# Two-layer trunk: attention, spatial gating, convolution and routed mixture of experts

A Trainium2 kernel in raw Bass, and a series of changes to it. Each change is traced through the code, then its result is given.

Two layers run on one core, each with a mixing stage followed by sixteen routed experts taken in eight pairs. The sync queue streams weights through an eight-unit ring that `landed` and `used` govern, and the tensor engine multiplies into eight PSUM banks. Routing on the vector engine gives each token a slot, `gather` collects tokens through one-hot `pick` matrices, and `combine` with `add_back` returns the weighted results to `acc`. The scalar engine does activations and evacuations, while Pool applies norm gains and shifts from `ln_par` into `h`. Counting semaphores order everything, and if `fullest` exceeds 64 slots each of the four engines that branch runs further rounds.

## The inputs

The reference program's inputs, by name, type and shape:

~~~text
x: float32 [1, 256, 1024]
ln_in_g: float32 [1024]
ln_in_b: float32 [1024]
w_in: float32 [2, 1024, 2560]
w_out: float32 [2, 1024, 1024]
sg_ln_g: float32 [2, 256]
sg_ln_b: float32 [2, 256]
sg_w: float32 [2, 4, 128, 128]
sg_b: float32 [2, 4, 128]
conv_w: float32 [2, 31, 256]
conv_b: float32 [2, 256]
conv_ln_g: float32 [2, 256]
conv_ln_b: float32 [2, 256]
ln_mix_g: float32 [2, 1024]
ln_mix_b: float32 [2, 1024]
w_router: float32 [1024, 16]
router_bias: float32 [16]
w_gate: float32 [2, 16, 1024, 512]
w_up: float32 [2, 16, 1024, 512]
w_down: float32 [2, 16, 512, 1024]
ln_ffn_g: float32 [2, 1024]
ln_ffn_b: float32 [2, 1024]
~~~

## The kernel

This version passes the check below. Parts that the changes do not touch are left out, as marked.

~~~python
import math
from contextlib import ExitStack
import numpy as np
import concourse.bass as bass
from concourse import mybir
ALU = mybir.AluOpType
ACT = mybir.ActivationFunctionType
AX_X = mybir.AxisListType.X
F32 = mybir.dt.float32
BF16 = mybir.dt.bfloat16
I32 = mybir.dt.int32
F32R = mybir.dt.float32r
P = 128
SEQ = 256
TB = SEQ // P
D = 1024
KC = D // P
DEPTH = 2
HD = 64
HEADS = 8
ATT = HEADS * HD
SG = 256
GROUPS = 4
CV = 256
CB = CV // P
TAPS = 31
PAD = TAPS - 1
EXPERTS = 16
EGROUPS = 4
PER_GROUP = EXPERTS // EGROUPS
DE = 512
FC = DE // P
PAIRS = EXPERTS // 2
SLOTS = 64
ROUNDS = SEQ // SLOTS
EPS = 1e-5
NEG = -1e30
ALPHA = (2.0 * DEPTH) ** 0.25
SCALE = HD ** -0.5
BANK = 512
STRIP = 32
UNIT = 4096
RING = 8
SLABS = 5 + 2
PAIR_UNITS = 6
LAYER_UNITS = SLABS + PAIR_UNITS * PAIRS
SLAB_COLS = [2048, 0, 512, 1536, 1024]
GROUP = 4
TURNS = GROUP * PAIR_UNITS // RING
ITERS = PAIRS // GROUP
assert GROUP * PAIR_UNITS % RING == 0
KEEP_START, KEEP_MIX, KEEP_ROUTER, KEEP_SLOTS = 18, 6, 18, 6
TR_ACT, TR_DVE = 2 * TB, 2 * TB
T_COS, T_SIN, T_IOTA, T_TIE, T_ID, T_FOLD, T_BEFORE, T_MASK = 0, 64, 128, 192, 208, 336, 352, 480
T_COLS = T_MASK + 256
OUT_CHUNKS = [4, 5, 6, 7, 0, 1, 2, 3]
SPLITS = 4
LN_TILES = 4 * TB
COL_NORMS = 2 * DEPTH
def constants():
    t = np.zeros((P, T_COLS), np.float32)
    half = HD // 2
    inv = (10000.0 ** (-np.arange(half, dtype=np.float64) / half)).astype(np.float32)
    ang = np.arange(SEQ, dtype=np.float32)[:, None] * inv[None, :]
    for b in range(TB):
        t[:, T_COS + b * half:T_COS + (b + 1) * half] = np.cos(ang[b * P:(b + 1) * P].astype(np.float64))
# ... lines 67 to 75 left out
def trunk(nc, x, ln_in_g, ln_in_b, w_in, w_out, sg_ln_g, sg_ln_b, sg_w, sg_b, conv_w, conv_b,
          conv_ln_g, conv_ln_b, ln_mix_g, ln_mix_b, w_router, router_bias, w_gate, w_up, w_down,
          ln_ffn_g, ln_ffn_b, table, out):
    with ExitStack() as ctx:
        def sb(name, shape, dt=F32):
            return ctx.enter_context(nc.sbuf_tensor(name, [P] + shape, dt))
        def sem(name):
            return ctx.enter_context(nc.semaphore(name))
        bank = [ctx.enter_context(nc.psum_tensor(f"bank{i}", [P, BANK], F32)) for i in range(8)]
# ... lines 85 to 251 left out
        def moe_sems(name):
            return {k: sem(f"{name}_{k}") for k in (
                "pick", "pick_w", "gathered", "xe", "pick_t", "back", "slot_gate", "silu", "hid", "hid_t", "hidT",
                "down_half", "y_hi", "y_lo", "comb", "added", "stats", "renumber")}
# ... lines 256 to 265 left out
        def unit_at(n):
            return ring[:, n % RING, :]
        def wait_unit(pe, n):
            pe.wait_ge(landed[n % RING], 16 * (n // RING + 1))
        def bcast_row(ap1d, n):
            return ap1d.rearrange("(a n) -> a n", a=1).to_broadcast([P, n])
        block = ctx.enter_context(nc.Block())
        @block.sync
        def _(sp):
# ... lines 275 to 282 left out
            def load_setup():
                sp.dma_start(ln_par[:, 0, :], bcast_row(ln_in_g, D)).then_inc(par_in, 16)
                sp.dma_start(ln_par[:, 1, :], bcast_row(ln_in_b, D)).then_inc(par_in, 16)
                sp.dma_start(taps_rows[0:DEPTH * TAPS, :], conv_w.rearrange("l k c -> (l k) c")).then_inc(setup_in, 16)
                sp.dma_start(taps_rows[DEPTH * TAPS:, :], conv_b).then_inc(setup_in, 16)
                sp.dma_start(sgb_rows, sg_b.rearrange("l g t -> (l g) t")).then_inc(setup_in, 16)
                sp.dma_start(sgw_rows, sg_w.rearrange("l g t s -> t (l g) s")).then_inc(setup_in, 16)
            def load_small():
                sp.dma_start(orders, table[:, T_BEFORE:T_COLS]).then_inc(small_in, 16)
                sp.wait_ge(pool_const, 4)
                sp.dma_start(w_rt[:, :, 0:EXPERTS], w_router.rearrange("(p c) n -> p c n", c=KC)).then_inc(small_in, 16)
                sp.dma_start(r_bias[:, :], bcast_row(router_bias, EXPERTS)).then_inc(small_in, 16)
                for dst, g, s in ((sg_ln, sg_ln_g, sg_ln_b), (cv_ln, conv_ln_g, conv_ln_b)):
                    for i, src in enumerate((g, s)):
                        sp.dma_start(dst[:, :, i, :],
                                     src.rearrange("(a l) n -> a l n", a=1).to_broadcast([P, DEPTH, SG]))\
                          .then_inc(small_in, 16)
            def load_slab(l, i, n):
                if n >= RING:
                    sp.wait_ge(used, n - RING + 1)
                dst = unit_at(n).rearrange("p (c n) -> p c n", c=KC)
                if i < 5:
                    src = w_in[l].rearrange("(p c) n -> p c n", c=KC)[:, :, SLAB_COLS[i]:SLAB_COLS[i] + BANK]
                else:
                    src = w_out[l].rearrange("(c p) n -> p c n", p=P)[:, :, (i - 5) * BANK:(i - 4) * BANK]
                if n == 0:
                    sp.dma_start(dst[:, :, CV:], src[:, :, CV:]).then_inc(first_half_in, 16)
                    sp.dma_start(dst[:, :, 0:CV], src[:, :, 0:CV]).then_inc(landed[0], 16)
                else:
                    sp.dma_start(dst, src).then_inc(landed[n % RING], 16)
            def load_pairs(l, ps, pairs, rnd, it):
                for j in range(pairs):
                    first = it * (2 * GROUP) + 2 * j
                    for u in range(PAIR_UNITS):
                        k = PAIR_UNITS * j + u
                        turn = rnd * (ITERS * GROUP * PAIR_UNITS) + it * (GROUP * PAIR_UNITS)
                        sp.wait_ge(ps.used, turn + (ps.used0 + k - RING + 1))
                        half = u // 2 if u < 4 else u - 4
                        if u < 4:
                            w = (w_gate, w_up)[u % 2][l].rearrange("e (p c) n -> p e (c n)", c=KC)
                        else:
                            w = w_down[l].rearrange("e (p c) n -> p e (c n)", c=FC)
                        src = w[:, bass.ds(first, 2), half * 2048:(half + 1) * 2048]
                        at = (ps.unit0 + k) % RING
                        sp.dma_start(ring[:, at, :].rearrange("p (e n) -> p e n", e=2), src)\
                          .then_inc(ps.landed[at], 16)
            def load_ffn_rows(l):
                sp.wait_ge(h_ready, 2 * TB * (l + 1))
                sp.dma_start(ln_par[:, 0, :], bcast_row(ln_ffn_g[l], D)).then_inc(par_in, 16)
                sp.dma_start(ln_par[:, 1, :], bcast_row(ln_ffn_b[l], D)).then_inc(par_in, 16)
            for l in range(DEPTH):
                main, more = passes[l]
                for i in range(SLABS):
                    load_slab(l, i, l * LAYER_UNITS + i)
                    if l and i == 0:
                        load_ffn_rows(l - 1)
                    if l == 0 and i == 0:
                        load_setup()
                    if l == 0 and i == 1:
                        load_small()
                load_pairs(l, main, PAIRS, 0, 0)
                if l == DEPTH - 1:
                    load_ffn_rows(l)
                sp.wait_ge(routed, l + 1)
                n = sp.value_load(fullest[0:1, l:l + 1], min_val=0, max_val=SEQ)
                with sp.If(n > SLOTS):
                    sp.wait_ge(used, (l + 1) * LAYER_UNITS)
                    sp.sem_inc(more.used, RING)
                    with sp.Fori(0, ROUNDS - 1) as rnd:
                        with sp.Fori(0, ITERS) as it:
                            load_pairs(l, more, GROUP, rnd, it)
                    sp.wait_ge(more.used, RING + (ROUNDS - 1) * PAIRS * PAIR_UNITS)
            for b in range(TB):
                sp.wait_ge(result_ready, b + 1)
                sp.dma_start(out[0, b * P:(b + 1) * P, :], h[:, b, :]).then_inc(out_done, 16)
            sp.wait_ge(out_done, 16 * TB)
        @block.tensor
        def _(pe):
            def setup():
# ... lines 362 to 369 left out
                for n in range(DEPTH * GROUPS):
                    mm = pe.transpose(bank[6 + n // 4][:, (n % 4) * P:(n % 4 + 1) * P], sgw_rows[:, n, :], ident)
                    if n % 4 == 3:
                        mm.then_inc(setup_pe, 1)
            def keep_clock(at, n):
                for _ in range(n):
                    pe.matmul(bank[at][:, :], ones_bf[:, :], ones_bf[:, :].unsqueeze(1).to_broadcast([P, 4, P]),
                              start=True, stop=True)
            def turn(src, b):
                for half in range(2):
                    dst = bank[2 * b + half]
                    for c in range(4):
                        mm = pe.transpose(dst[:, c * P:(c + 1) * P], src[:, b, 4 * half + c::KC], ident)
                    mm.then_inc(tr_pe, 1)
            def shift_strips():
                for n in range(DEPTH):
                    for c in range(KC):
                        q = c % 4 * STRIP
                        mm = pe.matmul(bank[5][q:q + STRIP, n:n + 1], w_rt[:, c, :], col_par[:, 2 * n + 1, 1, c:c + 1],
                                       start=c < 4, stop=c >= 4)
                mm.then_inc(shift_pe, 1)
            def wait_xT(l, stage, b):
                pe.wait_ge(tr_act, TR_ACT * l + TB * (stage // 2) + b + 1)
                pe.wait_ge(tr_dve, TR_DVE * l + TB * (stage // 2) + b + 1)
# ... lines 394 to 416 left out
            def rows_slab(n, banks):
                for b in range(TB):
                    block_slab(n, b, bank[banks[b]])
            def experts(l, ps, pairs, rnd, it):
                s = ps.s
                pairs_before = rnd * PAIRS + it * GROUP
                groups_before = rnd * ITERS + it
                def nth(name, j, k=1, per=1):
                    pe.wait_ge(s[name], pairs_before * per + ((ps.pair0 + j) * per + k))
                def nth_group(name, g, k, per):
                    pe.wait_ge(s[name], groups_before * per + ((ps.pair0 // GROUP + g) * per + k))
                def landed_unit(k):
                    at = (ps.unit0 + k) % RING
                    turns = rnd * (ITERS * TURNS * 16) + it * (TURNS * 16)
                    pe.wait_ge(ps.landed[at], turns + 16 * ((ps.load0 + k) // RING + 1))
                    return ring[:, at, :]
                def gather(g, chunks):
                    for c in chunks:
                        if c >= 2:
                            nth_group("xe", g, c - 1, KC)
                        elif c == 0 and g:
                            nth("back", GROUP * g - 1)
                            nth("slot_gate", GROUP * g - 1)
                        for b in range(TB):
                            if c == 0:
                                nth_group("pick", g, b + 1, TB)
                            for part in (n_hi, n_lo):
                                mm = pe.matmul(bank[c % 2][:, :], part[:, b, c::KC], pick[:, b, :],
                                               start=b == 0 and part is n_hi, stop=b == TB - 1 and part is n_lo)
                        mm.then_inc(s["gathered"], 1)
                def turn_pick(j):
                    nth("pick_w", j)
                    for b in range(TB):
                        mm = pe.transpose(bank[j % 2][:, b * P:(b + 1) * P], pick_w[:, b, :], ident)
                    mm.then_inc(s["pick_t"], 1)
                def gate_up(j):
                    g, at = j // GROUP, (j % GROUP) * P
                    for u in range(4):
                        if j % GROUP == 0 and u == 2:
                            gather(g, range(4, KC))
                        w = landed_unit(PAIR_UNITS * j + u).rearrange("p (e c n) -> p e c n", e=2, c=4)
                        for c in range(4):
                            k = 4 * (u // 2) + c
                            if j % GROUP == 0 and u % 2 == 0:
                                nth_group("xe", g, k + 1, KC)
                            for e in range(2):
                                mm = pe.matmul(bank[2 + u % 2][e * SLOTS:(e + 1) * SLOTS, :],
                                               xe[:, k, at + e * SLOTS:at + (e + 1) * SLOTS], w[:, e, c, :],
                                               start=k == 0, stop=k == KC - 1)
                        mm.then_inc(ps.used, 1)
                def turn_hid(j):
                    nth("hid", j)
                    for c in range(FC):
                        mm = pe.transpose(bank[2][:, c * P:(c + 1) * P], hid[:, c::FC], ident)
                    mm.then_inc(s["hid_t"], 1)
                def down(j):
                    nth("hidT", j)
                    for u in range(2):
                        w = landed_unit(PAIR_UNITS * j + 4 + u).rearrange("p (e c n) -> p e c n", e=2, c=2)
                        for n in range(2):
# ... lines 477 to 483 left out
                            if u == 1 and n == 0:
                                mm.then_inc(s["down_half"], 1)
                        mm.then_inc(ps.used, 1)
                def combine(j, parts):
                    for k in parts:
                        n, b = k // 2, k % 2
                        if k == 0:
                            nth("back", j)
                        if b == 0:
                            nth("y_lo", j, n + 1, 2)
                        if k >= 2:
                            nth("added", j, k - 1, 4)
                        elif j:
                            nth("added", j - 1, k + 3, 4)
                        for part in (y_hi, y_lo):
                            mm = pe.matmul(bank[(7, 4)[k % 2]][:, :], back[:, b, :], part[:, n * BANK:(n + 1) * BANK],
                                           start=part is y_hi, stop=part is y_lo)
                        mm.then_inc(s["comb"], 1)
                fullest_here = None
                gather(0, range(0, 4))
                for j in range(pairs):
                    if ps.main and j == pairs - 1:
                        pe.wait_ge(routed, l + 1)
                        fullest_here = pe.value_load(fullest[0:1, l:l + 1], min_val=0, max_val=SEQ)
                    gate_up(j)
                    if j == 0:
                        turn_pick(0)
                        turn_hid(0)
                    else:
                        combine(j - 1, (0, 1))
                        turn_hid(j)
                        combine(j - 1, (2, 3))
                        turn_pick(j)
                    down(j)
                    if (j + 1) % GROUP == 0 and j + 1 < pairs:
                        gather((j + 1) // GROUP, range(0, 4))
                combine(pairs - 1, range(4))
                return fullest_here
            pe.wait_ge(pool_const, 4)
            keep_clock(5, KEEP_START)
            pe.wait_ge(table_in, 16)
            for l in range(DEPTH):
                u0 = l * LAYER_UNITS
                for b in range(TB):
                    pe.wait_ge(norm_ready, 2 * TB * l + b + 1)
                    turn(normal, b)
                wait_xT(l, 0, TB - 1)
                w = unit_at(u0).rearrange("p (c n) -> p c n", c=KC)
                for k in (2, 3, 0, 1):
                    if l == 0 and k == 2:
                        pe.wait_ge(first_half_in, 16)
                    elif k == (2, 0)[l == 0]:
                        wait_unit(pe, u0)
                    for c in range(KC):
                        mm = pe.matmul(bank[4 + k // 2][:, (k % 2) * SEQ:(k % 2 + 1) * SEQ],
                                       w[:, c, k * P:(k + 1) * P], xT[:, c, :], start=c == 0, stop=c == KC - 1)
                mm.then_inc(used, 1)
# ... lines 541 to 633 left out
                for b in range(TB):
                    for c in range(2 * KC - SPLITS, 2 * KC):
                        mm = product(l, c, b)
                    if b == 0:
                        mm.then_inc(proj_pe, 1)
                if l == 0:
                    pe.wait_ge(w_rt_scaled, DEPTH)
                for b in range(TB):
                    pe.wait_ge(norm_ready, 2 * TB * l + TB + b + 1)
                    turn(normal, b)
                    if b == 0 and l == 0:
                        shift_strips()
                    if b == 0:
                        keep_clock(2, KEEP_MIX)
                    wait_xT(l, 2, b)
                    for c in range(KC):
                        q = c % 4 * STRIP
                        mm = pe.matmul(bank[4 + 2 * b][q:q + STRIP, 0:P], w_rt_gain[:, l, c, :],
                                       xT[:, c, b * P:(b + 1) * P], start=c < 4, stop=c >= 4)
                    mm.then_inc(strips_pe, 1)
                for b in range(TB):
                    pe.wait_ge(strips_copied, TB * l + b + 1)
                    mm = pe.matmul(bank[5][:, 64 + b * EXPERTS:64 + (b + 1) * EXPERTS], part_logits[:, b, :], fold,
                                   start=True, stop=True)
                mm.then_inc(router_pe, 1)
                keep_clock(7, KEEP_ROUTER)
                pe.wait_ge(mask_ready, l + 1)
                pe.wait_ge(casts, 3)
                pe.matmul(bank[5][:, 0:16], before_bf[:, :], mask_row[:, 0, :], start=True, stop=True)
                pe.matmul(bank[5][:, 16:32], ones_bf[:, :], mask_row[:, 0, :], start=True, stop=False)
                pe.matmul(bank[5][:, 16:32], before_bf[:, :], mask_row[:, 1, :], start=False, stop=True)
                pe.matmul(bank[5][:, 32:48], ones_bf[:, :], mask_row[:, 0, :], start=True, stop=False)
                pe.matmul(bank[5][:, 32:48], ones_bf[:, :], mask_row[:, 1, :], start=False, stop=True)\
                  .then_inc(before_pe, 1)
                keep_clock(7, KEEP_SLOTS)
                main, more = passes[l]
                pe.wait_ge(n_hi_ready, TB * (l + 1))
                pe.wait_ge(n_lo_ready, TB * (l + 1))
                n = experts(l, main, PAIRS, 0, 0)
                with pe.If(n > SLOTS):
                    with pe.Fori(0, ROUNDS - 1) as rnd:
                        with pe.Fori(0, ITERS) as it:
                            experts(l, more, GROUP, rnd, it)
        @block.scalar
        def _(act):
            def next_params(gain, shift, free_after):
                act.wait_ge(h_ready, free_after)
                act.dma_start(ln_par[:, 0, :], bcast_row(gain, D)).then_inc(par_in, 16)
                act.dma_start(ln_par[:, 1, :], bcast_row(shift, D)).then_inc(par_in, 16)
            def scaled_columns(stage, norm, parts):
                for b, half in parts:
# ... lines 685 to 700 left out
            def half_turned(l, b):
                act.wait_ge(tr_pe, 4 * (3 * l + 2) + 2 * b + 1)
                act.activation(xT[:, 0:4, b * P:(b + 1) * P], bank[2 * b][:, :].rearrange("p (c t) -> p c t", c=4),
                               ACT.Copy).then_inc(tr_act, 1)
            def strips_out(l, b):
                act.wait_ge(strips_pe, TB * l + b + 1)
                act.activation(part_logits[:, b, :], bank[4 + 2 * b][:, 0:P], ACT.Identity,
                               bias=shift_logits[:, l:l + 1]).then_inc(strips_copied, 1)
# ... lines 709 to 715 left out
            def normal_high(l, b):
                act.wait_ge(norm_ready, 2 * TB * l + TB + b + 1)
                act.activation(n_hi[:, b, :], normal[:, b, :], ACT.Copy).then_inc(n_hi_ready, 1)
            def experts(l, ps, pairs, rnd, it):
                s = ps.s
                pairs_before = rnd * PAIRS + it * GROUP
                groups_before = rnd * ITERS + it
                units_before = pairs_before * PAIR_UNITS
                def nth(name, j, k=1, per=1):
                    act.wait_ge(s[name], pairs_before * per + ((ps.pair0 + j) * per + k))
                def tokens(g):
                    for c in range(KC):
                        act.wait_ge(s["gathered"], groups_before * KC + ((ps.pair0 // GROUP + g) * KC + c + 1))
                        act.activation(xe[:, c, :], bank[c % 2][:, :], ACT.Identity,
                                       scale=col_par[:, 2 * l + 1, 0, c:c + 1], bias=col_par[:, 2 * l + 1, 1, c:c + 1])\
                           .then_inc(s["xe"], 1)
                for j in range(pairs):
                    if j % GROUP == 0:
                        tokens(j // GROUP)
                    act.wait_ge(ps.used, units_before + (ps.used0 + PAIR_UNITS * j + 3))
                    act.activation(silu, bank[2][:, :], ACT.Silu).then_inc(s["silu"], 1)
                    nth("pick_t", j)
                    act.activation(unread, bank[j % 2][:, 0:SEQ], ACT.Copy, accum_out=slot_gate[:, j % 2:j % 2 + 1])\
                       .then_inc(s["slot_gate"], 1)
                    nth("slot_gate", j)
                    if ps.main and j == 0:
                        act.wait_ge(h_ready, 2 * TB * (l + 1))
                    for n in range(2):
                        if n == 0:
                            nth("down_half", j)
                        else:
                            act.wait_ge(ps.used, units_before + (ps.used0 + PAIR_UNITS * (j + 1)))
                        act.activation(y_hi[:, n * BANK:(n + 1) * BANK], bank[5 + n][:, :], ACT.Copy,
                                       scale=slot_gate[:, j % 2:j % 2 + 1]).then_inc(s["y_hi"], 1)
            act.preload_act_table(ACT.Identity)
            act.wait_ge(col_par_in, 16 * 6)
            for l in range(DEPTH):
                scaled_columns(3 * l, 2 * l, [(0, 0), (1, 0)])
                act.wait_ge(used, l * LAYER_UNITS + 1)
                act.activation(conv_sig, bank[5][:, :].rearrange("p (c t) -> p c t", c=CB), ACT.Sigmoid)\
                   .then_inc(sig_ready, 1)
                next_params(ln_mix_g[l], ln_mix_b[l], 2 * TB * l + TB)
                act.wait_ge(conv_ln_done, TB * (l + 1))
                act.activation(mix[:, :, ATT + SG:D], mix[:, :, ATT + SG:D], ACT.Silu).then_inc(conv_out, 1)
# ... lines 760 to 804 left out
                experts(l, main, PAIRS, 0, 0)
                act.wait_ge(routed, l + 1)
                n = act.value_load(fullest[0:1, l:l + 1], min_val=0, max_val=SEQ)
                with act.If(n > SLOTS):
# ... lines 809 to 812 left out
        def _(pool):
            norms = [0]
            def inverse_deviations(n):
                for _ in range(n):
                    i = norms[0]
                    norms[0] += 1
                    pool.wait_ge(ln_var, i + 1)
                    pool.tensor_tensor(rstd[:, i:i + 1], var_eps[:, i:i + 1], half_neg[:, :], ALU.pow)\
                        .then_inc(ln_rstd, 1)
            pool.memset(half_neg[:, :], -0.5).then_inc(pool_const, 1)
            pool.memset(ones_bf[:, :], 1.0).then_inc(pool_const, 1)
            pool.memset(glu[:, :, 0:PAD], 0.0).then_inc(pool_const, 1)
            pool.memset(w_rt[:, :, EXPERTS:STRIP], 0.0).then_inc(pool_const, 1)
            pool.wait_ge(pool_const, 4)
            inverse_deviations(TB)
            pool.wait_ge(setup_in, 16 * 4)
# ... lines 829 to 831 left out
            def gain_and_shift(b, first):
                pool.wait_ge(norm_ready, first + b + 1)
                pool.wait_ge(par_in, 32 * (first // TB + 1))
                pool.tensor_tensor(h[:, b, :], normal[:, b, :], ln_par[:, 0, :], ALU.mult).then_inc(gain_step, 1)
                products[0] += 1
                pool.wait_ge(gain_step, products[0])
                pool.tensor_tensor(h[:, b, :], h[:, b, :], ln_par[:, 1, :], ALU.add).then_inc(h_ready, 1)
            def rotate(l, i):
                for b in range(TB):
# ... lines 841 to 846 left out
            for l in range(DEPTH):
# ... lines 848 to 861 left out
                inverse_deviations(TB)
                pool.wait_ge(main_sems["pick"], TB * (ITERS * l + 1))
                for b in range(TB):
                    gain_and_shift(b, 2 * TB * l + TB)
                for b in range(TB):
                    pool.wait_ge(h_ready, 2 * TB * l + TB + b + 1)
                    pool.tensor_scalar(acc[:, b, :], h[:, b, :], ALPHA, 1.0, ALU.mult, ALU.mult).then_inc(acc_init, 1)
                inverse_deviations(TB)
        @block.vector
        def _(dve):
            steps = [0]
            def step(ins):
                steps[0] += 1
                ins.then_inc(dve_step, 1)
                dve.wait_ge(dve_step, steps[0])
# ... lines 877 to 884 left out
            def norm_variance(b, parts):
                i = norms[0]
                norms[0] += 1
                step(dve.bn_aggr(mv[:, b, :], stats[:, b, 0:parts, :]))
                dve.tensor_scalar(var_eps[:, i:i + 1], mv[:, b, 1:2], EPS, None, ALU.add).then_inc(ln_var, 1)
                return i
            def norm_apply(i, src, dst, b, gain, shift, signal):
# ... lines 892 to 896 left out
            def norm_center(i, src, b):
                dve.wait_ge(ln_rstd, i + 1)
                dve.tensor_scalar(normal[:, b, :], src, mv[:, b, 0:1], rstd[:, i:i + 1], ALU.subtract, ALU.mult)\
                   .then_inc(norm_ready, 1)
            def layer_norms(src, dst, gain, shift, width, signal):
                i = [norm_stats(src(b), b, width) for b in range(TB)]
                for b in range(TB):
                    norm_apply(i[b], src(b), dst(b), b, gain, shift, signal)
            def half_turned(l, b):
                dve.wait_ge(tr_pe, 4 * (3 * l + 2) + 2 * b + 2)
                dve.tensor_copy(xT[:, 4:8, b * P:(b + 1) * P], bank[2 * b + 1][:, :].rearrange("p (c t) -> p c t", c=4))\
                   .then_inc(tr_dve, 1)
# ... lines 909 to 916 left out
            def w_low(l, i):
                dve.wait_ge(w_hi_ready, 2 * KC * l + i + 1)
                w, c = w_split[i % SPLITS], OUT_CHUNKS[i % KC]
                dve.tensor_tensor(w[:, 1, :], unit_at(l * LAYER_UNITS + 5 + i // KC)[:, c * BANK:(c + 1) * BANK],
                                  w[:, 0, :].bitcast(F32), ALU.subtract).then_inc(w_lo_ready, 1)
# ... lines 922 to 936 left out
            def residual(l, b, n):
                half = h[:, b, n * BANK:(n + 1) * BANK]
                step(dve.scalar_tensor_tensor(out=half, in0=half, scalar=ALPHA, in1=bank[4 + 2 * b + n][:, :],
                                              op0=ALU.mult, op1=ALU.add))
                return dve.bn_stats(stats[:, b, n, :], half)
# ... lines 942 to 950 left out
            def routing(l):
                sc = score[:, :, :].rearrange("p b e -> p (b e)")
                bi = biased[:, :, :].rearrange("p b e -> p (b e)")
                se = sel[:, :, :].rearrange("p b e -> p (b e)")
                ra = rank[:, :, :].rearrange("p b e -> p (b e)")
                ex = rt_e[:, :, :].rearrange("p b e -> p (b e)")
                dve.wait_ge(router_exp, l + 1)
                step(dve.tensor_scalar(ex, ex, 1.0, None, ALU.add))
                step(dve.reciprocal(sc, ex))
                step(dve.tensor_tensor(biased[:, :, :], score[:, :, :],
                                       r_bias[:, :].unsqueeze(1).to_broadcast([P, TB, EXPERTS]), ALU.add))
                def ranks(v, n, m, dst):
                    them = v.rearrange("p (g j) -> p g j", j=m).unsqueeze(2).to_broadcast([P, n, m, m])
                    one = v.rearrange("p (g j) -> p g j", j=m).unsqueeze(3).to_broadcast([P, n, m, m])
                    c0 = cmp[:, 0, 0:n * m * m].rearrange("p (g i j) -> p g i j", i=m, j=m)
                    c1 = cmp[:, 1, 0:n * m * m].rearrange("p (g i j) -> p g i j", i=m, j=m)
                    dve.tensor_tensor(c0, them, one, ALU.is_gt)
                    step(dve.tensor_tensor(c1, them, one, ALU.is_equal))
                    step(dve.tensor_tensor(c1, c1, tie.unsqueeze(1).to_broadcast([P, n, m, m]), ALU.mult))
                    step(dve.tensor_tensor(c0, c0, c1, ALU.add))
                    step(dve.tensor_reduce(dst, c0, AX_X, ALU.add))
                ranks(bi, TB * EGROUPS, PER_GROUP, ra.rearrange("p (g j) -> p g j", j=PER_GROUP))
                dve.tensor_scalar(se, ra, 2.0, None, ALU.is_lt)
                step(dve.scalar_tensor_tensor(out=ex, in0=ra, scalar=2.0, in1=bi, op0=ALU.is_lt, op1=ALU.mult))
                step(dve.tensor_reduce(gsum[:, 0, :], ex.rearrange("p (g j) -> p g j", j=PER_GROUP), AX_X, ALU.add))
                ranks(gsum[:, 0, :], TB, EGROUPS, gsum[:, 1, :].rearrange("p (g j) -> p g j", j=EGROUPS))
                chosen = mask_row[:, :, :].rearrange("p b (g j) -> p (b g) j", j=PER_GROUP)
                dve.scalar_tensor_tensor(out=chosen, in0=gsum[:, 1, :].unsqueeze(2).to_broadcast([P, TB * EGROUPS, PER_GROUP]),
                                         scalar=1.0, in1=se.rearrange("p (g j) -> p g j", j=PER_GROUP),
                                         op0=ALU.is_lt, op1=ALU.mult).then_inc(mask_ready, 1)
                dve.wait_ge(mask_ready, l + 1)
                step(dve.tensor_tensor(ra, mask_row[:, :, :].rearrange("p b e -> p (b e)"), sc, ALU.mult))
                step(dve.tensor_reduce(wsum[:, 0, :], rank[:, :, :], AX_X, ALU.add))
                step(dve.reciprocal(wsum[:, 1, :], wsum[:, 0, :]))
                for b in range(TB):
                    dve.tensor_scalar(gate[:, b, :], rank[:, b, :], wsum[:, 1, b:b + 1], None, ALU.mult)
                dve.wait_ge(before_pe, l + 1)
                for b in range(TB):
                    dve.scalar_tensor_tensor(out=slot[:, b, :], in0=bank[5][:, b * 16:(b + 1) * 16], scalar=1.0,
                                             in1=mask_row[:, b, :], op0=ALU.add, op1=ALU.mult)
                dve.tensor_reduce(fullest[:, l:l + 1], bank[5][:, 32:48], AX_X, ALU.max).then_inc(routed, 1)
                dve.wait_ge(routed, l + 1)
            def normal_low(l, b):
                dve.wait_ge(n_hi_ready, TB * l + b + 1)
                dve.tensor_tensor(n_lo[:, b, :], normal[:, b, :], n_hi[:, b, :].bitcast(F32), ALU.subtract)\
                   .then_inc(n_lo_ready, 1)
            def experts(l, ps, pairs, rnd, it):
# ... lines 998 to 1000 left out
                units_before = pairs_before * PAIR_UNITS
                def nth(name, j, k=1, per=1):
                    dve.wait_ge(s[name], pairs_before * per + ((ps.pair0 + j) * per + k))
                def picks(g):
                    if ps.rounds > 1:
                        dve.wait_ge(s["renumber"], rnd + 1)
                    for b in range(TB):
                        nums = slot[:, b, bass.ds(it * (2 * GROUP) + 2 * GROUP * g, 2 * GROUP)]
                        dve.tensor_tensor(pick[:, b, :].rearrange("p (e s) -> p e s", s=SLOTS),
                                          iota.unsqueeze(1).to_broadcast([P, 2 * GROUP, SLOTS]),
                                          nums.unsqueeze(2).to_broadcast([P, 2 * GROUP, SLOTS]), ALU.is_equal)\
                           .then_inc(s["pick"], 1)
                def weighted_picks(j):
                    g, at = j // GROUP, (j % GROUP) * P
                    dve.wait_ge(s["pick"], groups_before * TB + ((ps.pair0 // GROUP + g) * TB + TB))
                    wts = gate[:, :, bass.ds(it * (2 * GROUP) + 2 * j, 2)]
                    dve.tensor_tensor(pick_w.rearrange("p b (e s) -> p b e s", e=2),
                                      pick[:, :, at:at + P].bitcast(F32).rearrange("p b (e s) -> p b e s", e=2),
                                      wts.unsqueeze(3).to_broadcast([P, TB, 2, SLOTS]), ALU.mult).then_inc(s["pick_w"], 1)
                def add_back(j, parts):
                    for k in parts:
                        n, b = k // 2, k % 2
                        nth("comb", j, k + 1, 4)
                        a = acc[:, b, n * BANK:(n + 1) * BANK]
                        dve.tensor_tensor(a, a, bank[(7, 4)[k % 2]][:, :], ALU.add).then_inc(s["added"], 1)
                def sum_stats(j, parts):
                    for k in parts:
                        n, b = k // 2, k % 2
                        nth("added", j, k + 1, 4)
                        dve.bn_stats(stats[:, b, n, :], acc[:, b, n * BANK:(n + 1) * BANK]).then_inc(s["stats"], 1)
                picks(0)
                weighted_picks(0)
                fullest_here = dve.value_load(fullest[0:1, l:l + 1], min_val=0, max_val=SEQ) if ps.main else None
                for j in range(pairs):
                    nth("silu", j)
                    dve.wait_ge(ps.used, units_before + (ps.used0 + PAIR_UNITS * j + 4))
                    dve.tensor_tensor(hid, silu, bank[3][:, :], ALU.mult).then_inc(s["hid"], 1)
                    if ps.main and j == 1:
                        dve.wait_ge(acc_init, TB * (l + 1))
                    if j:
                        add_back(j - 1, (0, 1))
                    nth("hid_t", j)
                    dve.tensor_copy(hidT, bank[2][:, :].rearrange("p (c s) -> p c s", c=FC)).then_inc(s["hidT"], 1)
                    if j:
                        add_back(j - 1, (2, 3))
                    nth("slot_gate", j)
                    dve.tensor_scalar(back[:, :, :], bank[j % 2][:, 0:SEQ].rearrange("p (b t) -> p b t", b=TB), 0.0, None,
                                      ALU.is_gt).then_inc(s["back"], 1)
                    if j + 1 < pairs:
                        if (j + 1) % GROUP == 0:
                            picks((j + 1) // GROUP)
                        weighted_picks(j + 1)
                    for n in range(2):
                        nth("y_hi", j, n + 1, 2)
                        half = slice(n * BANK, (n + 1) * BANK)
                        dve.scalar_tensor_tensor(out=y_lo[:, half], in0=bank[5 + n][:, :],
                                                 scalar=slot_gate[:, j % 2:j % 2 + 1], in1=y_hi[:, half].bitcast(F32),
                                                 op0=ALU.mult, op1=ALU.subtract).then_inc(s["y_lo"], 1)
                for parts in ((0, 1), (2, 3)):
                    add_back(pairs - 1, parts)
                    sum_stats(pairs - 1, parts)
                dve.wait_ge(s["stats"], 4 * (rnd * ITERS + it + (l + 1 if ps.main else 1)))
                return fullest_here
            x_norm = []
            for b in range(TB):
                dve.wait_ge(x_in[b], 16)
                x_norm.append(norm_stats(h[:, b, :], b, D))
            for b in range(TB):
                norm_center(x_norm[b], h[:, b, :], b)
            dve.wait_ge(col_par_in, 16 * 6)
            for l in range(DEPTH):
                scaled_columns(3 * l, 2 * l)
                if l == 0:
                    dve.wait_ge(setup_pe, DEPTH + 1)
                    nt = DEPTH * TAPS + DEPTH
# ... lines 1076 to 1080 left out
                    dve.wait_ge(setup_copied, 1)
                    dve.wait_ge(pool_const, 4)
                dve.wait_ge(sig_ready, l + 1)
                dve.tensor_tensor(glu[:, :, PAD:PAD + SEQ], bank[4][:, :].rearrange("p (c t) -> p c t", c=CB),
                                  conv_sig, ALU.mult).then_inc(glu_ready, 1)
                dve.wait_ge(glu_ready, l + 1)
                dve.wait_ge(h_ready, 2 * TB * l + TB)
                for k in range(TAPS):
                    for cb in range(CB):
# ... lines 1090 to 1120 left out
                for qb in range(TB):
# ... lines 1122 to 1130 left out
                    step(ins)
                    dve.tensor_scalar(neg_max[:, qb, :], row_max[:, qb, :], -SCALE, None, ALU.mult).then_inc(max_ready, 1)
                over_sums(l, 0, 0, HEADS)
                dve.wait_ge(spatial_pe, l + 1)
# ... lines 1135 to 1155 left out
                for b in range(TB):
                    if b == 0:
                        dve.wait_ge(proj_pe, l + 1)
                    else:
                        dve.wait_ge(chunk_used, 2 * KC * (l + 1))
                    step(residual(l, b, 1))
                    i = norm_variance(b, 2)
                    if b == TB - 1:
                        half_turned(l, 0)
                    norm_center(i, h[:, b, :], b)
                normal_low(l, 0)
                half_turned(l, 1)
                normal_low(l, 1)
                routing(l)
                main, more = passes[l]
                n = experts(l, main, PAIRS, 0, 0)
                with dve.If(n > SLOTS):
                    with dve.Fori(0, ROUNDS - 1) as rnd:
                        dve.tensor_scalar(slot[:, :, :], slot[:, :, :], -float(SLOTS), None, ALU.add)\
                           .then_inc(more.s["renumber"], 1)
                        with dve.Fori(0, ITERS) as it:
                            experts(l, more, GROUP, rnd, it)
                if l < DEPTH - 1:
                    norm = [norm_variance(b, 2) for b in range(TB)]
                    for b in range(TB):
                        norm_center(norm[b], acc[:, b, :], b)
                else:
                    dve.wait_ge(par_in, 32 * (2 * l + 3))
                    norm = [norm_variance(b, 2) for b in range(TB)]
                    for b in range(TB):
                        norm_apply(norm[b], acc[:, b, :], h[:, b, :], b, ln_par[:, 0, :], ln_par[:, 1, :], result_ready)
_ORDER = ["x", "ln_in_g", "ln_in_b", "w_in", "w_out", "sg_ln_g", "sg_ln_b", "sg_w", "sg_b", "conv_w", "conv_b",
          "conv_ln_g", "conv_ln_b", "ln_mix_g", "ln_mix_b", "w_router", "router_bias", "w_gate", "w_up", "w_down",
          "ln_ffn_g", "ln_ffn_b"]
def kernel(**inputs):
# ... lines 1191 to 1194 left out
    for name in _ORDER:
        a = np.ascontiguousarray(inputs[name])
        arrays[f"in_{name}"] = a
        args.append(nc.dram_tensor(f"in_{name}", a.shape, mybir.dt.from_np(a.dtype), kind="ExternalInput").ap())
    arrays["in_table"] = constants()
    args.append(nc.dram_tensor("in_table", (P, T_COLS), F32, kind="ExternalInput").ap())
    args.append(nc.dram_tensor("out_0", (1, SEQ, D), F32, kind="ExternalOutput").ap())
# ... lines 1202 to 1205 left out
~~~

## The check

Each version is built for the chip and then run in the instruction-level simulator with its race detector on. The run must end, and the outputs must be finite and agree with the reference within bounds. A version can fail by a data race (a PSUM bank conflict among them), a semaphore race, a deadlock, NaN or inf, wrong values, a read of memory that it has not written, or a refusal by the build. The simulator fills memory that was never written with NaN and refuses most reads of bytes that still belong to an earlier tile.

## Change 1, to the kernel above

~~~diff
--- before.py
+++ after.py
@@ -334,15 +334,11 @@
                 main, more = passes[l]
                 for i in range(SLABS):
                     load_slab(l, i, l * LAYER_UNITS + i)
-                    if l and i == 0:
-                        load_ffn_rows(l - 1)
                     if l == 0 and i == 0:
                         load_setup()
                     if l == 0 and i == 1:
                         load_small()
                 load_pairs(l, main, PAIRS, 0, 0)
-                if l == DEPTH - 1:
-                    load_ffn_rows(l)
                 sp.wait_ge(routed, l + 1)
                 n = sp.value_load(fullest[0:1, l:l + 1], min_val=0, max_val=SEQ)
                 with sp.If(n > SLOTS):
@@ -499,12 +495,8 @@
                             mm = pe.matmul(bank[(7, 4)[k % 2]][:, :], back[:, b, :], part[:, n * BANK:(n + 1) * BANK],
                                            start=part is y_hi, stop=part is y_lo)
                         mm.then_inc(s["comb"], 1)
-                fullest_here = None
                 gather(0, range(0, 4))
                 for j in range(pairs):
-                    if ps.main and j == pairs - 1:
-                        pe.wait_ge(routed, l + 1)
-                        fullest_here = pe.value_load(fullest[0:1, l:l + 1], min_val=0, max_val=SEQ)
                     gate_up(j)
                     if j == 0:
                         turn_pick(0)
@@ -518,7 +510,6 @@
                     if (j + 1) % GROUP == 0 and j + 1 < pairs:
                         gather((j + 1) // GROUP, range(0, 4))
                 combine(pairs - 1, range(4))
-                return fullest_here
             pe.wait_ge(pool_const, 4)
             keep_clock(5, KEEP_START)
             pe.wait_ge(table_in, 16)
@@ -643,8 +634,8 @@
                     turn(normal, b)
                     if b == 0 and l == 0:
                         shift_strips()
-                    if b == 0:
-                        keep_clock(2, KEEP_MIX)
+                    elif b == 0:
+                        keep_clock(5, KEEP_MIX)
                     wait_xT(l, 2, b)
                     for c in range(KC):
                         q = c % 4 * STRIP
@@ -666,10 +657,12 @@
                 pe.matmul(bank[5][:, 32:48], ones_bf[:, :], mask_row[:, 1, :], start=False, stop=True)\
                   .then_inc(before_pe, 1)
                 keep_clock(7, KEEP_SLOTS)
+                pe.wait_ge(routed, l + 1)
+                n = pe.value_load(fullest[0:1, l:l + 1], min_val=0, max_val=SEQ)
                 main, more = passes[l]
                 pe.wait_ge(n_hi_ready, TB * (l + 1))
                 pe.wait_ge(n_lo_ready, TB * (l + 1))
-                n = experts(l, main, PAIRS, 0, 0)
+                experts(l, main, PAIRS, 0, 0)
                 with pe.If(n > SLOTS):
                     with pe.Fori(0, ROUNDS - 1) as rnd:
                         with pe.Fori(0, ITERS) as it:
@@ -739,7 +732,7 @@
                        .then_inc(s["slot_gate"], 1)
                     nth("slot_gate", j)
                     if ps.main and j == 0:
-                        act.wait_ge(h_ready, 2 * TB * (l + 1))
+                        next_params(ln_ffn_g[l], ln_ffn_b[l], 2 * TB * (l + 1))
                     for n in range(2):
                         if n == 0:
                             nth("down_half", j)
@@ -1060,7 +1053,6 @@
                     add_back(pairs - 1, parts)
                     sum_stats(pairs - 1, parts)
                 dve.wait_ge(s["stats"], 4 * (rnd * ITERS + it + (l + 1 if ps.main else 1)))
-                return fullest_here
             x_norm = []
             for b in range(TB):
                 dve.wait_ge(x_in[b], 16)
@@ -1167,8 +1159,9 @@
                 half_turned(l, 1)
                 normal_low(l, 1)
                 routing(l)
+                n = dve.value_load(fullest[0:1, l:l + 1], min_val=0, max_val=SEQ)
                 main, more = passes[l]
-                n = experts(l, main, PAIRS, 0, 0)
+                experts(l, main, PAIRS, 0, 0)
                 with dve.If(n > SLOTS):
                     with dve.Fori(0, ROUNDS - 1) as rnd:
                         dve.tensor_scalar(slot[:, :, :], slot[:, :, :], -float(SLOTS), None, ALU.add)\
~~~

The change moves the feed-forward norm row loads from the sync queue to `next_params` on the scalar queue, loads the slot count before `experts` on tensor and vector, and sends later-layer `keep_clock` to bank 5. Two things are to be checked: whether `bank[5]` has no pending reader when `keep_clock(5, KEEP_MIX)` writes it, and whether `ln_par` is overwritten only after Pool's last read.

`keep_clock(5, KEEP_MIX)` runs only for `l == 1` and `b == 0`; at `l == 0` that place holds `shift_strips`. Layer 1's `residual(l, 0, 1)` reads `bank[4 + 2 * b + n]`, bank 5, inside `step`, so the vector engine waits for it before `norm_center` adds to `norm_ready`. Two counts come at the start, two from layer 0's mix and two after its experts, so this one is the seventh. The tensor engine waits for 2*2*1 + 2 + 1 = 7 before `turn(normal, b)`, ahead of the clock matmuls. The expert `y_lo` reads of layer 0 stand earlier still in the vector queue. The later router and slot-count matmuls open each of their column ranges in bank 5 with `start=True`, so clock products are added to nothing.

The new `next_params` call waits for `h_ready` at 4 and 8. Pool adds to `h_ready` on the `ALU.add` that reads `ln_par[:, 1, :]`, after waiting through `gain_step` for the read of `ln_par[:, 0, :]`. Those counts therefore close Pool's reads of the mix rows. Row pairs then bring `par_in` to 96 and 160, and the vector engine's final wait asks for 32*(2*1 + 3) = 160.

Verdict: it passes the check.

Result: the version passed the check.

## Change 2, on top of change 1

~~~diff
--- before.py
+++ after.py
@@ -49,7 +49,7 @@
 TURNS = GROUP * PAIR_UNITS // RING
 ITERS = PAIRS // GROUP
 assert GROUP * PAIR_UNITS % RING == 0
-KEEP_START, KEEP_MIX, KEEP_ROUTER, KEEP_SLOTS = 18, 6, 18, 6
+KEEP_START, KEEP_MIX, KEEP_ROUTER, KEEP_SLOTS = 18, 6, 8, 3
 TR_ACT, TR_DVE = 2 * TB, 2 * TB
 T_COS, T_SIN, T_IOTA, T_TIE, T_ID, T_FOLD, T_BEFORE, T_MASK = 0, 64, 128, 192, 208, 336, 352, 480
 T_COLS = T_MASK + 256
@@ -326,10 +326,6 @@
                         at = (ps.unit0 + k) % RING
                         sp.dma_start(ring[:, at, :].rearrange("p (e n) -> p e n", e=2), src)\
                           .then_inc(ps.landed[at], 16)
-            def load_ffn_rows(l):
-                sp.wait_ge(h_ready, 2 * TB * (l + 1))
-                sp.dma_start(ln_par[:, 0, :], bcast_row(ln_ffn_g[l], D)).then_inc(par_in, 16)
-                sp.dma_start(ln_par[:, 1, :], bcast_row(ln_ffn_b[l], D)).then_inc(par_in, 16)
             for l in range(DEPTH):
                 main, more = passes[l]
                 for i in range(SLABS):
@@ -428,14 +424,14 @@
                     return ring[:, at, :]
                 def gather(g, chunks):
                     for c in chunks:
+                        if c == 0:
+                            nth_group("pick", g, 2, 2)
                         if c >= 2:
                             nth_group("xe", g, c - 1, KC)
                         elif c == 0 and g:
                             nth("back", GROUP * g - 1)
                             nth("slot_gate", GROUP * g - 1)
                         for b in range(TB):
-                            if c == 0:
-                                nth_group("pick", g, b + 1, TB)
                             for part in (n_hi, n_lo):
                                 mm = pe.matmul(bank[c % 2][:, :], part[:, b, c::KC], pick[:, b, :],
                                                start=b == 0 and part is n_hi, stop=b == TB - 1 and part is n_lo)
@@ -510,7 +506,8 @@
                     if (j + 1) % GROUP == 0 and j + 1 < pairs:
                         gather((j + 1) // GROUP, range(0, 4))
                 combine(pairs - 1, range(4))
-            pe.wait_ge(pool_const, 4)
+                nth("added", pairs - 1, 4, 4)
+            pe.wait_ge(pool_const, 3)
             keep_clock(5, KEEP_START)
             pe.wait_ge(table_in, 16)
             for l in range(DEPTH):
@@ -1023,7 +1020,6 @@
                         dve.bn_stats(stats[:, b, n, :], acc[:, b, n * BANK:(n + 1) * BANK]).then_inc(s["stats"], 1)
                 picks(0)
                 weighted_picks(0)
-                fullest_here = dve.value_load(fullest[0:1, l:l + 1], min_val=0, max_val=SEQ) if ps.main else None
                 for j in range(pairs):
                     nth("silu", j)
                     dve.wait_ge(ps.used, units_before + (ps.used0 + PAIR_UNITS * j + 4))
~~~

The change shortens two `keep_clock` runs, deletes unused code, hoists the `pick` wait, adds a final `added` wait and lowers the tensor engine's `pool_const` wait to 3. Two things are to be checked: whether `pool_const` at 3 orders all that the tensor engine reads after Pool's memsets, and whether the closing `added` count is reached in every `experts` call, `more` rounds included.

Pool issues its four memsets in order: `half_neg`, `ones_bf`, the `glu` pad, the `w_rt` pad, each adding 1 to `pool_const`. By the Trainium skill's "GPSIMD Engine Reference", a core starts the next Pool instruction only when its share of the previous one is finished, and an instruction completes when all eight cores are done. Count 3 therefore includes `ones_bf`, which `keep_clock` reads. The fourth memset matters to `shift_strips`, which reads `w_rt[:, c, :]`. Before it the tensor engine waits for `norm_ready` at 3, and the vector engine passes `dve.wait_ge(pool_const, 4)` before the `norm_center` that makes that third count.

The closing wait is `nth("added", pairs - 1, 4, 4)`. `add_back` adds four per pair: 32 in a main call, 16 in a `more` call, while `pairs_before` grows by 4 per `it` and 8 per `rnd`. The vector engine's `sum_stats(pairs - 1, parts)` waits for the same number at `k = 3`. The last `add_back` needs only `comb`, which `combine(pairs - 1, range(4))` posts before the closing wait. The hoisted `pick` wait asks for the second block's count, so both blocks are written.

Verdict: it passes the check.

Result: the version passed the check.

## Change 3, on top of change 1

~~~diff
--- before.py
+++ after.py
@@ -49,7 +49,7 @@
 TURNS = GROUP * PAIR_UNITS // RING
 ITERS = PAIRS // GROUP
 assert GROUP * PAIR_UNITS % RING == 0
-KEEP_START, KEEP_MIX, KEEP_ROUTER, KEEP_SLOTS = 18, 6, 18, 6
+KEEP_START, KEEP_MIX, KEEP_ROUTER, KEEP_SLOTS = 18, 6, 8, 3
 TR_ACT, TR_DVE = 2 * TB, 2 * TB
 T_COS, T_SIN, T_IOTA, T_TIE, T_ID, T_FOLD, T_BEFORE, T_MASK = 0, 64, 128, 192, 208, 336, 352, 480
 T_COLS = T_MASK + 256
@@ -1023,7 +1023,6 @@
                         dve.bn_stats(stats[:, b, n, :], acc[:, b, n * BANK:(n + 1) * BANK]).then_inc(s["stats"], 1)
                 picks(0)
                 weighted_picks(0)
-                fullest_here = dve.value_load(fullest[0:1, l:l + 1], min_val=0, max_val=SEQ) if ps.main else None
                 for j in range(pairs):
                     nth("silu", j)
                     dve.wait_ge(ps.used, units_before + (ps.used0 + PAIR_UNITS * j + 4))
~~~

The change lowers `KEEP_ROUTER` and `KEEP_SLOTS` and removes the vector engine's `fullest` load inside `experts`. Two things are to be checked: whether the matmuls after each `keep_clock(7, ...)` are ordered by semaphores alone and not by its length, and whether `dve.If` takes its `n` from the load after `routing`, with no remaining use of `fullest_here`.

After `keep_clock(7, KEEP_ROUTER)` stand `pe.wait_ge(mask_ready, l + 1)` and `pe.wait_ge(casts, 3)`, and only then the matmuls on `mask_row`. The vector instruction that writes `mask_row` carries the `mask_ready` increment. After `keep_clock(7, KEEP_SLOTS)` stand the waits on `routed`, `n_hi_ready` and `n_lo_ready`, and `gather` adds the wait on `pick`. These clock matmuls write only bank 7. Its earlier reader `residual(l, 1, 1)` precedes the `norm_ready` count waited for at `b = 1`, and its next use in `combine` opens with `start=part is y_hi`, which overwrites. Eight or three clock matmuls in place of eighteen or six therefore alter no ordered access.

`routing(l)` ends with `dve.wait_ge(routed, l + 1)`, and the next line loads `n` from `fullest[0:1, l:l + 1]`. In the version it starts from, `experts` has no return and its result is discarded, so the deleted assignment was the last mention of `fullest_here` on the vector engine. Column `l` is written only by `routing(l)`, so `dve.If` tests the same number that the sync, scalar and tensor engines load.

Verdict: it passes the check.

Result: the version passed the check.

## Change 4, to the kernel above

~~~diff
--- before.py
+++ after.py
@@ -334,15 +334,11 @@
                 main, more = passes[l]
                 for i in range(SLABS):
                     load_slab(l, i, l * LAYER_UNITS + i)
-                    if l and i == 0:
-                        load_ffn_rows(l - 1)
                     if l == 0 and i == 0:
                         load_setup()
                     if l == 0 and i == 1:
                         load_small()
                 load_pairs(l, main, PAIRS, 0, 0)
-                if l == DEPTH - 1:
-                    load_ffn_rows(l)
                 sp.wait_ge(routed, l + 1)
                 n = sp.value_load(fullest[0:1, l:l + 1], min_val=0, max_val=SEQ)
                 with sp.If(n > SLOTS):
~~~

The change removes both calls of `load_ffn_rows` from the sync engine's layer loop and leaves the other engines as they are. Two things are to be checked: whether `par_in` still reaches every count that Pool's `gain_and_shift` and the vector engine's final wait require, and whether `ln_par` holds `ln_ffn_g` and `ln_ffn_b` when the feed-forward norms read it.

`par_in` gains 32 per row pair. With the calls gone, `load_setup` gives 32 and the scalar engine's `next_params(ln_mix_g[l], ln_mix_b[l], 2 * TB * l + TB)` gives 32 in each layer. After layer 0 the count is 64 and `h_ready` is 4. `h_ready` rises only in `gain_and_shift`. Pool's calls for counts 5 and 6 take layer 0's closing norm, `norm_ready` 5 and 6, so `first` is 4 and they wait for `par_in` at 32*(4//2 + 1) = 96.

The next 32 must come from layer 1's `next_params`, which first waits for `h_ready` at 2*2*1 + 2 = 6. Pool holds `h_ready` at 4 while it waits for 96, and the scalar engine holds `par_in` at 64 while it waits for 6. The vector engine stops on the same 6 before its tap loop, so the tensor engine gets no further mix norm and the sync queue soon gets no more freed ring units.

`ln_par` still holds layer 0's mix rows, and nothing loads `ln_ffn_g` or `ln_ffn_b` into it. No norm reads the wrong rows, because Pool's wait stops first. The vector engine's final 160 also lies out of reach.

Verdict: it deadlocks.

Result: the version deadlocked.

~~~text
DeadlockException: Deadlock detected!
simulate(): machine quiescent with 54 timeline(s) still parked — deadlock:
  core 0 I-2488: parked on DeviceAcquire { device: Engine { engine: PE, component: WAIT_STAGE }, role: OTHER, parts: DeviceParts { mask: 65535, mode: 0 } }
  core 0 I-2488: parked on SemWait { wait: SyncWait { sync_type: semaphore, id: 135, ant_name: Some("conv_step"), wait_mode: sem_ge_imm, wait_value: Some(124), wait_reg: None }, receive_overhead_ns: 29 }
  core 0 I-2489: parked on DeviceAcquire { device: Engine { engine: PE, component: WAIT_STAGE }, role: OTHER, parts: DeviceParts { mask: 65535, mode: 0 } }
  core 0 I-2490: parked on DeviceAcquire { device: Engine { engine: PE, component: WAIT_STAGE }, role: OTHER, parts: DeviceParts { mask: 65535, mode: 0 } }
[cut]
~~~

## Change 5, to the kernel above

~~~diff
--- before.py
+++ after.py
@@ -666,6 +666,8 @@
                 pe.matmul(bank[5][:, 32:48], ones_bf[:, :], mask_row[:, 1, :], start=False, stop=True)\
                   .then_inc(before_pe, 1)
                 keep_clock(7, KEEP_SLOTS)
+                pe.wait_ge(routed, l + 1)
+                n = pe.value_load(fullest[0:1, l:l + 1], min_val=0, max_val=SEQ)
                 main, more = passes[l]
                 pe.wait_ge(n_hi_ready, TB * (l + 1))
                 pe.wait_ge(n_lo_ready, TB * (l + 1))
~~~

The change adds a wait on `routed` and a load of `fullest` on the tensor engine before `experts`, whose return value still replaces `n` afterwards. Two things are to be checked: whether `routed` can reach `l + 1` without any tensor instruction placed after the new wait, and whether `pe.If` tests a valid `n` with both loads present.

`routed` is raised by the vector engine's `tensor_reduce` in `routing(l)`. That stream passes `dve.wait_ge(router_exp, l + 1)`, raises `mask_ready`, runs its own `step` waits, and then needs `dve.wait_ge(before_pe, l + 1)`. The tensor engine has already passed `pe.wait_ge(mask_ready, l + 1)`, so `router_exp` lies behind both engines. `before_pe` is attached to the last `bank[5][:, 32:48]` matmul, which stands ahead of `keep_clock(7, KEEP_SLOTS)` and of the new wait. No later tensor instruction is required for the reduction, so the wait clears with one count per layer: 1, then 2.

The new load binds `n` from `fullest[0:1, l:l + 1]` after that wait, so it reads a written cell. Then `n = experts(l, main, PAIRS, 0, 0)` rebinds the name to `fullest_here`, assigned at `j == pairs - 1`, here `j = 7`, after a second `pe.wait_ge(routed, l + 1)`. Column `l` has no other writer, so the two loads give one number. `pe.If(n > SLOTS)` tests the second; the first is unused. The `more` calls return `None`, and that result is discarded.

Verdict: it passes the check.

Result: the version passed the check.
